# A change to a kernel

A Trainium2 kernel in raw Bass. Each change is traced through the code before it is run; then its result is given, and at the end why.

## The inputs

From the reference program:

~~~python
D_MODEL = 1024
BATCH = 1
SEQ = 1024
DEPTH = 2
N_MIXERS = 2
N_RET_LAYERS = (DEPTH + N_MIXERS - 1) // N_MIXERS
N_NA_LAYERS = DEPTH // N_MIXERS
MIX_WIDTH = D_MODEL
MEM_LEN = 256
MEM_HEADS = 4
MEM_WIDTH = D_MODEL // 4
MEM_HEAD_DIM = MEM_WIDTH // MEM_HEADS
TOK_WIDTH = MIX_WIDTH - MEM_WIDTH
RET_HEADS = 6
RET_HEAD_DIM = TOK_WIDTH // RET_HEADS
RET_CHUNK = 128
RET_ROPE_BASE = 10000.0
GN_EPS = 1e-5
NA_HEADS = 12
NA_HEAD_DIM = TOK_WIDTH // NA_HEADS
GRID_W = 64
NA_WIN_R = 8
NA_WIN_C = 16
NA_QB = 16
NA_KB = 32
FFN_HIDDEN = ((8 * D_MODEL + 3 * 256 - 1) // (3 * 256)) * 256
EPS = 1e-6
kernel_name = "hybrid_retention_natten_memory_encoder"
_drawn_inputs = setup_inputs
def setup_inputs(seed: int = 0) -> dict:
    key = jax.random.key(seed)
    ks = jax.random.split(key, 16)
    f32 = jnp.float32
    x = jax.random.normal(ks[0], (BATCH, SEQ, D_MODEL), f32)
    mem = jax.random.normal(ks[1], (BATCH, MEM_LEN, D_MODEL), f32)
    norm_g = 1.0 + 0.02 * jax.random.normal(ks[2], (DEPTH, 4, D_MODEL), f32)
    mem_norm_g = 1.0 + 0.02 * jax.random.normal(ks[3], (D_MODEL,), f32)
    mem_w_kv = jax.random.normal(ks[4], (D_MODEL, 2 * MEM_WIDTH), f32) * D_MODEL ** -0.5
    ret_w_in = jax.random.normal(ks[5], (N_RET_LAYERS, D_MODEL, 4 * TOK_WIDTH + MEM_WIDTH), f32) * D_MODEL ** -0.5
    ret_w_out = jax.random.normal(ks[6], (N_RET_LAYERS, MIX_WIDTH, D_MODEL), f32) * MIX_WIDTH ** -0.5
    ret_gn_g = 1.0 + 0.02 * jax.random.normal(ks[7], (N_RET_LAYERS, TOK_WIDTH), f32)
    ret_gn_b = 0.02 * jax.random.normal(ks[8], (N_RET_LAYERS, TOK_WIDTH), f32)
    base = jnp.log(-jnp.log(1.0 - 2.0 ** (-5.0 - jnp.arange(RET_HEADS, dtype=f32))))
    ret_decay = base[None, None, :] + 0.05 * jax.random.normal(ks[9], (N_RET_LAYERS, 2, RET_HEADS), f32)
    na_w_in = jax.random.normal(ks[10], (N_NA_LAYERS, D_MODEL, 3 * TOK_WIDTH + MEM_WIDTH), f32) * D_MODEL ** -0.5
    na_w_out = jax.random.normal(ks[11], (N_NA_LAYERS, MIX_WIDTH, D_MODEL), f32) * MIX_WIDTH ** -0.5
    na_rpb = 0.1 * jax.random.normal(ks[12], (N_NA_LAYERS, NA_HEADS, 2 * NA_WIN_R - 1, 2 * NA_WIN_C - 1), f32)
    ffn_w_in = jax.random.normal(ks[13], (DEPTH, D_MODEL, 2 * FFN_HIDDEN), f32) * D_MODEL ** -0.5
    ffn_w_out = jax.random.normal(ks[14], (DEPTH, FFN_HIDDEN, D_MODEL), f32) * FFN_HIDDEN ** -0.5
    return {"x": x, "mem": mem, "norm_g": norm_g, "mem_norm_g": mem_norm_g, "mem_w_kv": mem_w_kv,
            "ret_w_in": ret_w_in, "ret_w_out": ret_w_out, "ret_gn_g": ret_gn_g, "ret_gn_b": ret_gn_b,
            "ret_decay": ret_decay, "na_w_in": na_w_in, "na_w_out": na_w_out, "na_rpb": na_rpb,
            "ffn_w_in": ffn_w_in, "ffn_w_out": ffn_w_out}
def setup_inputs(seed=0):
    import zlib
    import numpy as np
    out = dict(_drawn_inputs(seed))
    spreads = {}
    factors = {'mem_norm_g': 8.0, 'ret_gn_g': 12.435, 'ret_gn_b': 26.221, 'na_rpb': 25.409}
    for name, (base, spread) in spreads.items():
        noise = np.random.default_rng([zlib.crc32(name.encode()), seed]).standard_normal(out[name].shape)
        drawn = base * np.exp(spread * noise) if base else spread * noise
        out[name] = __import__('jax').numpy.asarray(drawn.astype(out[name].dtype))
    for name, factor in factors.items():
        out[name] = (out[name] * factor).astype(out[name].dtype)
    return out
~~~

## The kernel

This version passes the check below. Parts that the changes do not touch are left out, as marked.

~~~python
import numpy as np
from contextlib import ExitStack
import concourse.bass as bass
from concourse import mybir
P = 128
D = 1024
KD = D // P
SEQ = 1024
HALF = SEQ // 2
TT = HALF // P
MEM = 256
RH = 6
HP = 6
ROWS, GW = 16, 64
WR, WC = 8, 16
# ... lines 16 to 19 left out
QC, KC, KR = 32, 40, 9
OFFS = 2 * WR - 2
BIASW = KC + 8
V_ROWS = (0, 3, 6, 2, 5, 8, 4, 7, 10, 9, 12, 11, 14)
RPB_PAD = 64
# ... lines 25 to 34 left out
def unit_rows():
    rows, at = [], 0
    for count, times, phase in ((4, 1, "mem"), (4 * RH + 2, 1, "ret"), (KD, 2, "out"),
                                (3 * HP + 2, 1, "na"), (KD, 2, "out")):
        for _ in range(times):
            rows += list(range(at, at + count))
        at += count
    return rows
# ... lines 43 to 59 left out
def trunk_program(nc, wpack, w1, w2, x, mem, gains, gain_rows, gn, decay, rpb, ropes, decay_consts, na_masks, ident_c, out):
# ... lines 61 to 63 left out
    AX = mybir.AxisListType
# ... lines 65 to 74 left out
    KB = 1024
    base = (nc.sbuf_base + 31) // 32 * 32
    def at(name, shape, dt, off):
        return nc.alloc_sbuf_tensor_at(name, shape, dt, offset=base + off)
# ... lines 79 to 81 left out
    SM = 36 * KB
# ... lines 83 to 92 left out
    negmax = at("negmax", [P, 4, 2], F32, SM + 1920)
# ... lines 94 to 100 left out
    maxraw = at("maxraw", [P, 4, 2], F32, SM + 2400)
# ... lines 102 to 104 left out
    Z = SM + 3 * KB
    Y = at("Y", [P, TT, D], F32, Z)
# ... lines 107 to 113 left out
    X = Z + 38 * KB
    aT = at("aT", [P, 2, 2, KD, HALF], F32R, X)
    catf = at("catf", [P, KD, SEQ], F32, X)
    catT = at("catT", [P, 2, 2, KD, HALF], F32R, X + 32 * KB)
    OPS = at("OPS", [P, SLOTS, 2, HALF], F32R, 12 * KB)
    OPX = at("OPX", [P, 2, 2, HALF], F32R, X + 104 * KB)
    AOP = at("AOP", [P, 7, 2, 4, HALF], F32R, X)
    S3R = at("S3R", [P, 4, HALF], F32, X + 40 * KB)
    RAWA = at("RAWA", [P, 2, 4, HALF], F32, X + 48 * KB)
    RAWB = at("RAWB", [P, 4, HALF], F32, X + 64 * KB)
    S2R = at("S2R", [P, 4, HALF], F32, X + 72 * KB)
    S1R = at("S1R", [P, 4, HALF], F32, X + 88 * KB)
    TW = at("TW", [P, 4, HALF], F32, X + 112 * KB)
    s1 = at("s1", [P, HALF], F32, X + 120 * KB)
    u2 = at("u2", [P, HALF], F32, X + 122 * KB)
    up1 = at("up1", [P, HALF], F32, X + 124 * KB)
    sg0 = at("sg0", [P, HALF], F32, X + 126 * KB)
    sg1 = at("sg1", [P, HALF], F32, X + 128 * KB)
# ... lines 132 to 134 left out
    BW = at("BW", [P, 5, K2, HALF], F32, X)
    Y1 = at("Y1", [P, TT, D], F32, X + 112 * KB)
    Yb = at("Yb", [P, TT, D], F32, X + 96 * KB)
    W = X + 64 * KB
    W += 6 * KB
    bdK = at("bdK", [P, 2, 2 * MEM], F32, W + 53 * KB)
    memV = at("memV", [P, 2, 2 * P], F32, W + 57 * KB)
    MQ = at("MQ", [P, 2, SEQ], F32, Z + 16 * KB)
    SB = at("SB", [P, 3, 512], F32, Z + 24 * KB)
# ... lines 144 to 158 left out
    mvT = at("mvT", [P, 2, MEM], F32, W + 17 * KB)
    qpair = at("qpair", [P, 2, ROWS, 2 * QC], F32, W)
    TRswap = at("TRswap", [P, OFFS, BIASW], F32, W + 8 * KB)
    TB = at("TB", [P, 2, 2, OFFS, KC], F32, W + 16 * KB)
    nmask = at("nmask", [P, 2 * 2 * KC + KR], F32, W + 25 * KB)
    vTn = at("vTn", [P, 2, ROWS * KC], F32, W + 25 * KB + 768)
    TI = at("TI", [P, 2, 2, KR, KC], F32, W + 30 * KB + 768)
    Vc = at("Vc", [P, 2 * len(V_ROWS), P], F32, W + 36 * KB + 512)
    TR = at("TR", [P, OFFS, BIASW], F32, W + 49 * KB + 512)
    with ExitStack() as ctx:
        PS = ctx.enter_context(nc.psum_tensor("PS", [P, 8, 512], F32))
# ... lines 170 to 202 left out
        s_mm, s_add, s_exp, s_nrm, s_tr, pt_ev, pv, o_ev = (
            sem(n) for n in ("s_mm", "s_add", "s_exp", "s_nrm", "s_tr", "pt_ev", "pv", "o_ev"))
        vn_tr, vn_a, vn_d = sem("vn_tr"), sem("vn_a"), sem("vn_d")
        rpb_st, tb_ld, tb_m, tb_rdy, nmask_ld = (
            sem("rpb_st"), sem("tb_ld"), sem("tb_m"), sem("tb_rdy"), sem("nmask_ld"))
        d_own, p_own, a_own = sem("d_own"), sem("p_own"), sem("a_own")
# ... lines 209 to 239 left out
            return Hb[:, xi, :] if xi < 2 else Yb[:, xi - 2, :] if xi < 6 else Y[:, xi - 6, :]
        GAIN = [4, 0, 0, 1, 1, 2, 2, 3, 3]
        U_OUT = [U_OUT0, U_OUT1]
        U_IN = [U_RET, U_NA]
        N_IN = [4 * RH + 2, 3 * HP + 2]
        R_ROW = 32
        R_END = [16, R_ROW + HP * ROWS]
        RUN_A0 = (0, 16, 0, 0)
        RUN_A1 = (16, 16, 0, 8)
        def o_count(r):
            return r if r <= R_ROW else R_ROW + (r - R_ROW) // 4
        DIRECT = (7, 15)
        def stored(c):
            return 16 * len([b for b in range(c % 2, c + 1, 2) if b not in DIRECT])
        def unit_bank(n):
# ... lines 255 to 260 stand in the diff
            first = min(max(2 * j - WR // 2, 0), ROWS - WR)
            return first, WR if edge else KR, 2 * j, t % 2
        def chunks(t):
            first, n, _, w = window(t)
            return [(2 * V_ROWS.index(first + r) + w, KC * min(3, n - r)) for r in range(0, n, 3)]
        PIECES = 3 * KD
        AHEAD, EARLY = 3, 5
        def pieces_at(t, total, steps, early=0):
            left = total - early
            return range(early + left * t // steps, early + left * (t + 1) // steps) if t < steps else range(0)
        def units_done(t, total, steps, early=0):
            return [u for u in range(total // KD) if KD * u + KD - 1 in pieces_at(t, total, steps, early)]
        def steps(run):
            return run[1] + 3
        LAST = ROWS + 4
        def w_slot(n):
# ... lines 277 to 346 left out
        def _(sp):
# ... lines 348 to 412 left out
            def cat_back(l, th, tiles):
                cols = slice(HALF * th, HALF * th + HALF)
                sp.wait_ge(*USED[U_OUT[l] - 1])
                for k in tiles:
                    sp.wait_ge(oc_st[k % 2], stored(8 * l + k))
                    sp.dma_start(catf[:, k, cols], cat_dram[l, k, :, cols]).then_inc(cat_ld[th][k], 16)
# ... lines 419 to 463 left out
            def ffn(l):
                first = len(W1_EARLY)
                for m in range(first - 1, first + 1):
                    load_w1(l, m)
                for j in range(KH):
                    for m in (first + 2 * j + 1, first + 2 * j + 2):
# ... lines 470 to 521 left out
            for first in (0, RPB_PAD + rpb_n):
                sp.dma_start(bass.AP(rpb_dram, first, [[8, 8], [1, 8]]),
# ... lines 524 to 527 left out
            sp.dma_start(memkv_dram[:, 0:1024], bdK[:, :, :].rearrange("p a c -> p (a c)")).then_inc(mkv_st, 16)
# ... lines 529 to 548 left out
            def load_bias(hp):
                if hp:
                    sp.wait_ge(tb_rdy, hp)
                for g in range(2):
                    for p in range(2):
                        first = RPB_PAD + (2 * hp + g) * 465 + 31 * (1 - p) - 24
                        src = bass.AP(rpb_dram, first, [[1, QC], [31, OFFS], [1, BIASW]])
                        for half, dst in ((g, TR), (1 - g, TRswap)):
                            at_p = 2 * QC * half + QC * p
# ... lines 558 to 562 left out
            sp.dma_start(bdK[:, :, :].rearrange("p a c -> p (a c)"), memkv_dram[:, 0:1024]).then_inc(mkv_ld, 16)
# ... lines 564 to 588 left out
        def _(pool):
            done = [0]
            own = [0]
            def link(ins):
                own[0] += 1
                ins.then_inc(p_own, 1)
                pool.wait_ge(p_own, own[0])
# ... lines 596 to 603 left out
            def inv_rms(col, ready, need, signal):
                pool.wait_ge(ready, need)
                link(pool.tensor_scalar(msq[:, col:col + 1], sumsq[:, col:col + 1], 1.0, 1e-6, ALU.mult, ALU.add))
# ... lines 607 to 610 left out
            def post_factor(s, th, i):
# ... lines 612 to 617 left out
                link(pool.tensor_tensor(msq[:, N_T + e:N_T + e + 1], sumsq[:, N_T + e:N_T + e + 1],
                                        halfsq[:, col:col + 1], ALU.add))
                pool.tensor_tensor(rstd[:, N_T + e:N_T + e + 1], msq[:, N_T + e:N_T + e + 1], minus_half[:, 0:1], ALU.pow)\
                    .then_inc(post_rs, 1)
            def first_halves(s, th):
                col = half_sum(s, th, 0)
                pool.wait_ge(y_half, halves(s, th, TT - 1))
                link(pool.tensor_scalar(halfsq[:, col:col + TT], halfsq[:, col:col + TT], 1e-6, None, ALU.add))
# ... lines 626 to 639 left out
            def combine(l, j, p):
# ... lines 641 to 648 left out
                lo, hi = slice(0, HALF), slice(HALF, 2 * HALF)
# ... lines 650 to 721 left out
            pool.memset(bdK[:, :, :], 0.0).then_inc(zer, 1)
# ... lines 723 to 736 left out
            for h in range(RH + 1):
# ... lines 738 to 741 left out
                if h:
# ... lines 743 to 745 left out
                    for d in range(2):
                        ins = pool.tensor_tensor(qfb[:, d, :].rearrange("p (a c) -> p a c", a=8),
                                                 qT[:, (h - 1) % 2, :].rearrange("p (a c) -> p a c", a=8),
                                                 QD[:, d, h - 1:h, :].to_broadcast([P, 8, P]), ALU.mult)
# ... lines 750 to 752 left out
                    link(pool.tensor_scalar(gvar[:, :], mv[:, :, 1], 1.0, 1e-5, ALU.mult, ALU.add))
# ... lines 754 to 760 left out
            def mask_bias(hp):
                pool.wait_ge(tb_ld, 128 * (hp + 1))
                if hp >= 2:
                    pool.wait_ge(s_add, R_ROW + ROWS * (hp - 1))
                for w in range(2):
                    t = TB[:, hp % 2, w, :, :]
                    mul, add = (nmask[:, (2 * w + i) * KC:(2 * w + i + 1) * KC].rearrange("p (a c) -> p a c", a=1)
                                .to_broadcast([P, OFFS, KC]) for i in range(2))
                    link(pool.tensor_tensor(t, (TR, TRswap)[w][:, :, 8 - 8 * w:8 - 8 * w + KC], mul, ALU.mult))
                    link(pool.tensor_tensor(t, t, add, ALU.add))
                    rows = nmask[:, 4 * KC:4 * KC + KR].rearrange("p (a c) -> p a c", c=1).to_broadcast([P, KR, KC])
                    ins = pool.tensor_tensor(TI[:, hp % 2, w, :, :], t[:, 2:2 + KR, :], rows, ALU.add)
                    if w == 0:
                        link(ins)
                ins.then_inc(tb_rdy, 1)
# ... lines 776 to 785 left out
        def _(act):
# ... lines 787 to 799 left out
            def square(src, total, ready, need, signal):
# ... lines 801 to 805 left out
                act.activation(junk[n % 2][:, 0:src.shape[1]], src, ACT.Square, scale=1.0 / 32, accum_out=total).then_inc(signal, 1)
# ... lines 807 to 810 left out
            def turn(t, part=range(KD)):
                width = MEM if t == 0 else HALF
# ... lines 813 to 817 left out
                for k in part:
# ... lines 819 to 824 left out
                    bank = turn_bank(t, k)
                    dst = aT[:, th, 0, k, 0:width]
                    if t in (3, 7):
                        act.activation(RAWA[:, k // 4, k % 4, :], PS[:, bank, :], ACT.Copy, scale=gT[:, GAIN[t], k:k + 1])
                        dst = AOP[:, k // 4, 0, k % 4, :]
                    act.activation(dst, PS[:, bank, 0:width], ACT.Copy,
                                   scale=gT[:, GAIN[t], k:k + 1]).then_inc(a_hi, 1)
            def post_square(s, th, half, i):
                bank = PS[:, (D0[s // 2] if half else 4 - D0[s // 2]) + i, :]
                need = 16 * (s // 2) + 8 * th + 4 * half + i + 1
                if half:
                    square(bank, total(N_T + 8 * s + 4 * th + i), y_done, need, y_sq)
                else:
                    col = half_sum(s, th, i)
                    square(bank, halfsq[:, col:col + 1], y_done, need, y_half)
# ... lines 840 to 1002 left out
                        pre_square(s, 0, q - 62)
                    if 68 <= q < 72:
                        col = half_sum(s, 1, q - 68)
                        square(Y1[:, q - 68, HALF:D], halfsq[:, col:col + 1], g_ed, 24 * l + 17 + q - 68, y_half)
                    if 72 <= q < 76 and l == 0:
                        turn(5, (2 * q - 144, 2 * q - 143))
                if l == 0:
                    his(U_NA + 1)
                for i in range(TT):
                    square(Y1[:, i, 0:HALF], total(N_T + 8 * s + TT + i), g_ed, 24 * l + 21 + i, y_sq)
                if l == 0:
                    his(U_NA + 2)
                post_out(s, 1)
            def probs(r, is_mem):
                act.wait_ge(s_add, r + 1)
# ... lines 1018 to 1026 stand in the diff
                else:
                    keys = KC * window((r - R_ROW) % ROWS)[1]
                    act.activation(SB[:, r % 3, 0:keys], SB[:, r % 3, 0:keys], ACT.Exp, bias=negmax[:, r % 4, 0:1], scale=-1.0,
                                   accum_out=rowsum[:, r % 4, 0:1]).then_inc(s_exp, 1)
            def take_pt(r):
                act.wait_ge(s_tr, r + 1)
                if r >= 3:
                    act.wait_ge(pv, r - 2)
                if r < R_ROW:
                    parts = [(P, 0, 512)]
                elif window((r - R_ROW) % ROWS)[1] == KR:
                    parts = [(3 * KC, 0, 3 * P)]
                else:
                    parts = [(3 * KC, 0, 2 * P), (2 * KC, 2 * P, 3 * P)]
                for keys, c0, c1 in parts:
                    ins = act.activation(PT[0:keys, r % 3, c0:c1], PS[0:keys, banks(r)[1], c0:c1], ACT.Copy)
# ... lines 1043 to 1048 left out
            def mem_step(run, t):
                r0, tiles = run[:2]
                if t < tiles:
                    probs(r0 + t, True)
                if 0 <= t - 2 < tiles:
                    take_pt(r0 + t - 2)
# ... lines 1055 to 1077 left out
            act.activation(mvT[:, 0, :], PS[:, 0, 0:MEM], ACT.Copy).then_inc(ev_act, 1)
            act.wait_ge(w_used, 4)
            act.activation(mvT[:, 1, :], PS[:, 2, 0:MEM], ACT.Copy).then_inc(ev_act, 1)
# ... lines 1081 to 1086 left out
            take(U_RET, MQ[:, 0, :])
            his(U_RET + 4)
            take(U_RET + 1, MQ[:, 1, :])
# ... lines 1090 to 1122 left out
            for h in range(1, RH + 1):
# ... lines 1124 to 1155 left out
                for b in range(2):
                    ins = act.activation(PS[:, b, :], PS[:, b, :], ACT.Identity,
                                         scale=gnT[:, 0, g:g + 1], bias=gnT[:, 1, g:g + 1])
# ... lines 1159 to 1166 left out
            take(U_NA, MQ[:, 0, :])
            his(U_NA + 4)
            take(U_NA + 1, MQ[:, 1, :])
# ... lines 1170 to 1181 left out
            def take_query_value(hp, i):
# ... lines 1183 to 1186 left out
                if i == 2:
                    act.wait_ge(*USED[n])
                    for th in range(2):
                        for w in range(2):
                            first = (GW - KC) * w
                            ins = act.activation(
                                vTn[:, w, th * ROWS // 2 * KC:(th + 1) * ROWS // 2 * KC].rearrange("p (a c) -> p a c", c=KC),
                                PS[:, 2 * (n % 2) + th, :].rearrange("p (a c) -> p a c", c=GW)[:, :, first:first + KC],
# ... lines 1195 to 1200 left out
            for hp in range(1, HP + 1):
                for i, c in enumerate((0, 16)):
                    act.wait_ge(vn_tr, 4 * hp - 3 + 2 * i)
                    for b in range(2):
                        ins = act.activation(Vc[0:3 * KC, c + 4 * b:c + 4 * b + 4, :].rearrange("p a c -> p (a c)"),
                                             PS[0:3 * KC, 4 + b, :], ACT.Copy)
                    ins.then_inc(vn_a, 1)
                r0 = R_ROW + ROWS * (hp - 1)
# ... lines 1209 to 1211 left out
                for t in range(LAST):
                    if t < ROWS:
                        probs(r0 + t, False)
                    if 0 <= t - 2 < ROWS:
                        take_pt(r0 + t - 2)
# ... lines 1217 to 1226 left out
        def _(dve):
            own = [0]
            place = [None]
            def link(ins):
                own[0] += 1
                ins.then_inc(d_own, 1)
                dve.wait_ge(d_own, own[0])
            def pre(xi, src, dst):
                dve.wait_ge(pre_rs, xi + 1)
                dve.tensor_scalar(dst, src, rstd[:, xi:xi + 1], None, ALU.mult).then_inc(xs, 1)
            def turn(t, part=range(KD)):
                width = MEM if t == 0 else HALF
                th = 1 if t in (2, 6) else 0
                for k in part:
                    bank = turn_bank(t, k)
# ... lines 1242 to 1245 left out
                    dve.scalar_tensor_tensor(out=lo, in0=PS[:, bank, 0:width],
                                             scalar=gT[:, GAIN[t], k:k + 1],
                                             in1=hi.bitcast(F32),
                                             op0=ALU.mult, op1=ALU.subtract).then_inc(a_lo, 1)
            def post_in_tile(s, th, i):
                Yt = y_tiles(s, th)
                dve.wait_ge(y_sq, 8 * s + 4 * th + i + 1)
                dve.tensor_tensor(Yt[:, i, :], Yt[:, i, :], gB[:, :], ALU.mult).then_inc(y_cp, 1)
            def post_half(s, th, half, i):
                cols = slice(HALF * half, HALF * half + HALF)
                if half:
# ... lines 1257 to 1259 left out
                bank = PS[:, (D0[s // 2] if half else 4 - D0[s // 2]) + i, :]
                dve.tensor_tensor(y_tiles(s, th)[:, i, cols], bank, gB[:, cols], ALU.mult).then_inc(y_cp if half else y_late, 1)
            def post_in_late(s, i, half):
                cols = slice(HALF * half, HALF * half + HALF)
                if half:
# ... lines 1265 to 1267 left out
                dve.tensor_tensor(Y1[:, i, cols], Y1[:, i, cols], gB[:, cols], ALU.mult).then_inc(y_late if half else y_cp, 1)
            def post_add(s, th, i):
# ... lines 1270 to 1274 left out
                dve.scalar_tensor_tensor(out=Hb[:, i, :], in0=Yt[:, i, :], scalar=rstd[:, N_T + e:N_T + e + 1],
                                         in1=Hb[:, i, :], op0=ALU.mult, op1=ALU.add).then_inc(h_new, 1)
# ... lines 1277 to 1307 left out
            def turn_second(l):
# ... lines 1309 to 1312 left out
                for k in range(4):
                    dve.wait_ge(r_a, 4 * l + k + 1)
                    ins = dve.scalar_tensor_tensor(out=S1R[:, k, :], in0=PS[:, late_bank(l, k), :], scalar=gT[:, gain, 4 + k:5 + k],
                                                   in1=RAWB[:, k, :], op0=ALU.mult, op1=ALU.add)
# ... lines 1317 to 1327 left out
            def lo_second(l):
                gain = GAIN[4 * l + 4]
                dve.wait_ge(o_used, N_IN_FF * l + 4)
                for k in range(4):
                    ins = dve.scalar_tensor_tensor(out=AOP[:, 6, 1, k, :], in0=PS[:, late_bank(l, k), :],
                                                   scalar=gT[:, gain, 4 + k:5 + k], in1=AOP[:, 6, 0, k, :].bitcast(F32),
                                                   op0=ALU.mult, op1=ALU.subtract)
                ins.then_inc(r_lo, 1)
            def hidden_sum(l, j, p):
# ... lines 1337 to 1344 left out
                dve.tensor_tensor(dst, PS[:, in_bank(l, j, p), :], with_, ALU.add).then_inc(f_ed, 1)
            def hidden_part(l, j, part):
                g, pair = KH * l + j, K2 * l + j // 2
                if part == 0:
# ... lines 1349 to 1352 left out
                    dve.tensor_tensor(HT[:, 2 + j % 2, :], sg0_of(j), up0[:, :], ALU.mult).then_inc(f_h, 1)
                    dve.wait_ge(f_ea, gated(l, j, 2))
                    dve.tensor_tensor(HT[:, j % 2, :], sg1[:, :], up1[:, :], ALU.mult).then_inc(f_h, 1)
                elif part == 1:
# ... lines 1357 to 1360 left out
                    dve.tensor_tensor(HT[:, 4, :], HT[:, 2, :], HT[:, 3, :], ALU.add).then_inc(f_s, 1)
# ... lines 1362 to 1394 left out
            def out_sum(l, turn, part, tiles=range(TT)):
                lo, hi = slice(0, HALF), slice(HALF, D)
                for i in tiles:
                    x, y = PS[:, D0[l] + i, :], PS[:, 4 - D0[l] + i, :]
                    dst, bank, with_ = ((Y1[:, i, hi], x, Y1[:, i, lo]), (Y[:, i, hi], y, Y1[:, i, hi]),
# ... lines 1400 to 1411 left out
                    dve.tensor_tensor(dst, bank, with_, ALU.add).then_inc(g_ed, 1)
# ... lines 1413 to 1418 left out
            def ffn(l):
# ... lines 1420 to 1451 left out
                        out_sum(l, q // K2 - 1, (2, 3, 4)[q // K2 - 4])
                    if q == 59:
                        dve.wait_ge(g_ld, 16 * (s + 1))
                    if 59 <= q < 63:
                        post_in_tile(s, 0, q - 59)
                    if 61 <= q < 65:
                        post_add(s, 0, q - 61)
                    if 64 <= q < 68 and l == 0:
                        post_scale(s, 0, q - 64)
                    if 72 <= q < 76 and l == 0:
                        turn(5, (2 * q - 144, 2 * q - 143))
                    if 69 <= q < 73:
                        post_in_late(s, q - 69, 1)
                for i in range(TT + 1):
                    if i < TT:
                        out_sum(l, 6, 5, (i,))
                    if i:
                        post_in_late(s, i - 1, 0)
                post_out(s, 1)
            def peak(r, is_mem, t=0, hp=0):
                dve.wait_ge(s_mm, r + 1)
                if r >= 4:
# ... lines 1474 to 1481 stand in the diff
                        dve.wait_ge(tb_rdy, hp + 1)
                    if r >= 3:
                        dve.wait_ge(s_tr, r - 2)
                    first, n, row, w = window(t)
                    dr = first - row + WR - 2
                    bias = (TI[:, hp % 2, w, :, :] if n == KR else TB[:, hp % 2, w, dr:dr + WR, :]).rearrange("p a c -> p (a c)")
                    dve.tensor_tensor_reduce(SB[:, r % 3, 0:n * KC], PS[:, bank, 0:n * KC], bias, -1.0, 3.0e38,
                                             ALU.add, ALU.min, negmax[:, r % 4, 0:1]).then_inc(s_add, 1)
            def normalise(r, is_mem):
                dve.wait_ge(s_exp, r + 1)
                n = 2 if is_mem else 1
                link(dve.reciprocal(rowinv[:, r % 4, 0:n], rowsum[:, r % 4, 0:n]))
                w = MEM if is_mem else KC * window((r - R_ROW) % ROWS)[1]
                for g in range(n):
                    part = SB[:, r % 3, w * g:w * g + w]
                    ins = dve.tensor_scalar(part, part, rowinv[:, r % 4, g:g + 1], None, ALU.mult)
                ins.then_inc(s_nrm, 1)
            def output_place(c):
                if c in DIRECT:
                    dve.wait_ge(*USED[U_OUT[c // 8] - 1])
                    return catf[:, c % 8, :]
                if c >= 2:
                    dve.wait_ge(oc_st[c % 2], stored(c - 2))
                return OC[:, c % 2, :]
            def mem_step(run, t):
                r0, tiles, _, c0 = run
                q = t - 4
                if 0 <= q < tiles:
                    r, i = r0 + q, q % 8
                    if i == 0:
                        place[0] = output_place(c0 + q // 8)
                    if i % 2:
                        dve.wait_ge(pv, r + 1)
                        dve.tensor_copy(place[0][:, (i - 1) * P:(i + 1) * P], PS[:, banks(r)[2], 0:2 * P]).then_inc(o_ev, 2)
                    if i == 7:
                        dve.wait_ge(o_ev, o_count(r + 1))
                        dve.engine_nop().then_inc(oc_rdy, 1)
                if t < tiles:
                    peak(r0 + t, True)
                if 0 <= t - 1 < tiles:
                    normalise(r0 + t - 1, True)
            def cat_split(l, pieces):
                for piece in pieces:
                    th, k = piece // KD, piece % KD
                    dve.wait_ge(cat_hi, 16 * l + piece + 1)
                    dve.tensor_tensor(catT[:, th, 1, k, :], catf[:, k, HALF * th:HALF * th + HALF],
                                      catT[:, th, 0, k, :].bitcast(F32), ALU.subtract).then_inc(cat_lo, 1)
            def rotate(n, dst, parts=range(4)):
                dve.wait_ge(*USED[n])
                for part in parts:
                    th = part // 2
                    cols = slice(HALF * th, HALF * th + HALF)
                    src = PS[:, unit_bank(n) + th, :]
                    if part % 2 == 0:
                        dve.tensor_tensor(dst[:, cols], src, ropeC[:, cols], ALU.mult)
                        link(dve.tensor_tensor(rtmp[0:64, :], src[64:128, :], ropeS[64:128, cols], ALU.mult))
                    else:
                        link(dve.tensor_tensor(rtmp[64:128, :], src[0:64, :], ropeS[0:64, cols], ALU.mult))
                        ins = dve.tensor_tensor(dst[:, cols], dst[:, cols], rtmp[:, :], ALU.add)
                        if th == 0:
                            link(ins)
# ... lines 1543 to 1549 left out
            def memory_keys(n):
                dve.wait_ge(*USED[n])
                for g in range(2):
                    ins = dve.tensor_copy(bdK[64 * g:64 * g + 64, n, MEM * g:MEM * g + MEM],
                                          PS[64 * g:64 * g + 64, 2 * n, 0:MEM])
# ... lines 1555 to 1570 left out
            def decays(t):
                if t == 2:
                    dve.wait_ge(dec_e, 1)
                    link(dve.tensor_scalar(lg[:, :, :].rearrange("p a c -> p (a c)"), lgb[:, :], -1.0, None, ALU.mult))
                    dve.wait_ge(zer, 2)
                    dve.wait_ge(rpb_st, 48)
                    for d in range(2):
                        ins = dve.tensor_scalar(kprod[:, d, :], lg[:, d, :], colc[:, d:d + 1], None, ALU.mult)
                    ins.then_inc(dec_rdy, 1)
                if t == 3:
                    dve.wait_ge(dec_e, 2)
                    link(dve.tensor_scalar(kdec[:, :, :], kdec[:, :, :], float(P) ** -0.5, None, ALU.mult))
                if 4 <= t < 4 + RH:
                    h = t - 4
                    dve.wait_ge(dec_e, 4 + h)
                    dve.tensor_tensor(dexp[:, 0, :], dexp[:, 0, :], dconst[:, 2, :], ALU.mult)
                    link(dve.tensor_tensor(dexp[:, 1, :], dexp[:, 1, :], dconst[:, 3, :], ALU.mult))
                    dve.tensor_tensor(DM[:, h, :], dexp[:, 0, :], dexp[:, 1, :], ALU.add).then_inc(dec_rdy, 1)
# ... lines 1589 to 1593 left out
            def values(h):
# ... lines 1595 to 1599 left out
                for b in range(2):
                    ins = dve.tensor_tensor(ST[:, 4 * b:4 * b + 4, :], PS[:, b, :].rearrange("p (a c) -> p a c", a=4),
                                            DM[:, h - 1:h, :].to_broadcast([P, 4, P]), ALU.mult)
                ins.then_inc(st_rdy, 1)
            def scan(h, beside=None):
                g = h - 1
                dve.wait_ge(kv_mm, h)
                def kv(c, d):
                    bank = (2, 3, 0, 1)[c // 2]
                    return PS[:, bank, 256 * (c % 2) + P * d:256 * (c % 2) + P * d + P]
                for c in range(7):
                    dve.scalar_tensor_tensor(out=states[:, c + 1, 0, :], in0=states[:, c, 0, :],
                                             scalar=cdec[:, 0, g:g + 1], in1=kv(c, 0), op0=ALU.mult, op1=ALU.add)
                    b = 7 - c
                    ins = dve.scalar_tensor_tensor(out=states[:, b - 1, 1, :], in0=states[:, b, 1, :],
                                                   scalar=cdec[:, 1, g:g + 1], in1=kv(b, 1),
                                                   op0=ALU.mult, op1=ALU.add)
                    if c < 6:
                        link(ins)
# ... lines 1619 to 1621 left out
            def group_norm(h, beside=None):
# ... lines 1623 to 1625 left out
                link(ins)
# ... lines 1627 to 1632 left out
                for c in range(8):
                    ins = dve.tensor_scalar(ST[:, c, :], PS[:, 2 + c // 4, (c % 4) * P:(c % 4 + 1) * P],
                                            mv[:, c, 0:1], grstd[:, c:c + 1], ALU.subtract, ALU.mult)
                ins.then_inc(yn_rdy, 1)
            def gated_values(h):
# ... lines 1638 to 1642 left out
                for b in range(2):
                    cols = slice(HALF * b, HALF * b + HALF)
                    ins = dve.tensor_tensor(dst[:, cols], OC[:, c % 2, cols], PS[:, b, :], ALU.mult)
# ... lines 1646 to 1689 left out
            for hp in range(1, HP + 1):
                dve.wait_ge(vn_tr, 4 * hp - 2)
                for b in range(2):
                    ins = dve.tensor_copy(Vc[0:3 * KC, 8 + 4 * b:8 + 4 * b + 4, :].rearrange("p a c -> p (a c)"),
                                          PS[0:3 * KC, 6 + b, :])
                ins.then_inc(vn_d, 1)
                dve.wait_ge(vn_tr, 4 * hp)
                dve.tensor_copy(Vc[0:2 * KC, 24:26, :].rearrange("p a c -> p (a c)"), PS[0:2 * KC, 6, 0:2 * P]).then_inc(vn_d, 1)
                g = hp - 1
                r0 = R_ROW + ROWS * g
                if hp == HP:
                    cat_split(1, range(1))
                for t in range(LAST):
                    q = t - 4
                    if 0 <= q < ROWS and q % 4 == 3:
                        if q == 3:
                            place[0] = output_place(9 + hp)
                        dve.wait_ge(pv, r0 + q + 1)
                        for w in range(2):
                            ins = dve.tensor_copy(
                                place[0][:, (q - 3) * GW:(q + 1) * GW]
                                .rearrange("q (j p w c) -> q w j p c", p=2, w=2, c=QC)[:, w, :, :, :],
                                PS[:, 7, 0:4 * GW].rearrange("q (j w p c) -> q w j p c", w=2, p=2, c=QC)[:, w, :, :, ::-1])
                        ins.then_inc(o_ev, 1)
                        if q == ROWS - 1:
                            dve.wait_ge(o_ev, o_count(r0 + ROWS))
                            dve.engine_nop().then_inc(oc_rdy, 1)
                    if t < ROWS:
                        peak(r0 + t, False, t, g)
                    if 0 <= t - 1 < ROWS:
                        normalise(r0 + t - 1, False)
                    if hp < HP and 1 in units_done(t, PIECES, ROWS, EARLY):
                        take_k(U_NAH + 3 * hp + 1)
                    if hp == HP and t in (2, 5, 8, 11, 14):
                        cat_split(1, [(t + 1) // 3])
            out_phase(1)
            ffn(1)
        @block.tensor
        def _(pe):
            def three(dst, stat, mov, start, stop, onto=False):
                pe.matmul(dst, stat[0], mov[0], start=start, stop=False, skip_group_check=onto)
                pe.matmul(dst, stat[0], mov[1], start=False, stop=False, skip_group_check=onto)
                return pe.matmul(dst, stat[1], mov[0], start=False, stop=stop, skip_group_check=onto)
            def wtile(n, k):
                c = slice(k * P, (k + 1) * P)
                return whi[:, w_slot(n), c], wlo[:, w_slot(n), c]
            def turn(t, free, part=range(KD)):
                if N_TURNS[t] == 4:
# ... lines 1738 to 1800 left out
            def out_rows(l, st, k, tiles=range(TT), free=None):
# ... lines 1802 to 1805 left out
                for i in tiles:
# ... lines 1807 to 1809 left out
                    rows, f = slice(i * P, (i + 1) * P), slice(HALF * (k % 2), HALF * (k % 2) + HALF)
                    ins = three(PS[:, (D0[l] if fh else 4 - D0[l]) + i, :], (catT[:, th, 0, k, rows], catT[:, th, 1, k, rows]),
# ... lines 1812 to 1814 left out
                if k % 2 and tiles[-1] == TT - 1 and USED[n][0] is w_used:
                    ins.then_inc(w_used, 1)
            def out_unit(l, st, u, tiles=range(TT), free=None):
                out_rows(l, st, 2 * u, tiles, free)
                out_rows(l, st, 2 * u + 1, tiles)
# ... lines 1820 to 1822 left out
            def turn_second(l, part, tiles=range(TT)):
                t = 4 * l + 4
                if part == 0 and tiles[0] == 0:
                    pe.wait_ge(y_cp, 16 * l + 2 * TT)
                for i in tiles if part == 0 else ():
# ... lines 1828 to 1839 left out
            def in_product(l, q):
# ... lines 1841 to 1865 left out
                for k in range(4):
                    if j == 0 and p in "12":
                        pe.wait_ge(a_lo, a_before(4 * l + 3) + KD)
                    c = slice(k * P, (k + 1) * P)
# ... lines 1870 to 1873 left out
            def out_product(l, q, tiles=range(TT)):
# ... lines 1875 to 1878 left out
                for i in tiles:
# ... lines 1880 to 1887 left out
                    c = slice(i * P, (i + 1) * P)
# ... lines 1889 to 1893 left out
                if tiles[-1] == TT - 1:
# ... lines 1895 to 1912 left out
            def out_project(l):
                def second(i):
                    if l == 0:
                        return [(oc_rdy, 8)] if i < 2 else [(yn_rdy, RH)]
                    return [[(s_exp, R_END[1])], [(s_exp, R_END[1])], [(pt_ev, R_END[1])], [(oc_rdy, 16)]][i]
                def third(i):
                    return [(y_late, halves(2 * l, 0, i))]
                def fourth(i):
                    return [(y_cp, 16 * l + i + 1)]
                t = 4 * l + 3
                for k in range(6, KD):
                    out_rows(l, 0, k, range(2 if l == 0 and k == 6 else 0, TT))
                for st, free in ((1, second), (2, third)):
                    for u in range(4):
                        out_unit(l, st, u, free=free)
                def turned_free(k):
                    return [(y_late, halves(2 * l, 1, TT - 1))] if k < 4 else [(a_lo, a_before(t) + k - 3)]
                out_unit(l, 3, 0, free=fourth)
                turn(t, turned_free, range(4))
                out_unit(l, 3, 1)
                turn(t, turned_free, range(4, 8))
# ... lines 1934 to 1948 stand in the diff
                    pe.wait_ge(pt_ev, r)
                width, sizes = P, [P] * 4
                if r >= R_ROW:
                    width, sizes = 3 * KC, [keys for _, keys in chunks((r - R_ROW) % ROWS)]
                for c, keys in enumerate(sizes):
                    ins = pe.transpose(PS[0:keys, banks(r)[1], c * P:(c + 1) * P],
                                       SB[:, r % 3, c * width:c * width + keys], ident[:, :])
                ins.then_inc(s_tr, 1)
# ... lines 1957 to 1965 stand in the diff
                    turn_probs(r0 + t - 2)
                for n, k in fill[2:]:
                    project(n, k)
                last = t - 3
                for q in (last - 1, last) if 0 <= last < tiles and last % 2 else ():
                    r = r0 + q
                    hp = hp0 + q // 8
                    pe.wait_ge(pt_ev, r + 1)
                    if r and r % 2 == 0:
                        pe.wait_ge(o_ev, o_count(r))
                    for kc in range(2):
                        for g in range(2):
                            ins = pe.matmul(PS[64 * g:64 * g + 64, banks(r)[2], (r % 2) * P:(r % 2 + 1) * P],
                                            memV[:, kc, P * hp + 64 * g:P * hp + 64 * g + 64],
                                            PT[:, r % 3, (2 * g + kc) * P:(2 * g + kc + 1) * P],
                                            start=(kc == 0), stop=(kc == 1))
# ... lines 1982 to 1984 left out
            for n in range(4):
# ... lines 1986 to 1988 left out
                for k in range(KD):
                    if n == 0:
                        pe.wait_ge(a_lo, k + 1)
                    ins = three(PS[:, 2 * (n % 2), 0:MEM], wtile(n, k), (aT[:, 0, 0, k, 0:MEM], aT[:, 0, 1, k, 0:MEM]),
# ... lines 1993 to 2011 left out
            def chunk_scores(h):
# ... lines 2013 to 2031 left out
                for c in range(8):
                    cc = slice(c * P, (c + 1) * P)
# ... lines 2034 to 2036 left out
            def chunk_states(h):
                pe.wait_ge(vfb_rdy, h)
                pe.wait_ge(v_rdy, h)
                for c in range(8):
                    if c == 4:
                        pe.wait_ge(st_rdy, h)
                    bank = (2, 3, 0, 1)[c // 2]
                    ins = pe.matmul(PS[:, bank, 256 * (c % 2):256 * (c % 2) + 256], Ktok[:, c, :],
                                    vfb[:, c, :, :].rearrange("p a c -> p (a c)"), start=True, stop=True)
                ins.then_inc(kv_mm, 1)
            def chunk_outputs(h):
                pe.wait_ge(scan_rdy, h)
                pe.wait_ge(qfb_rdy, h)
                for c in range(8):
                    dst = PS[:, 2 + c // 4, (c % 4) * P:(c % 4 + 1) * P]
                    cc = slice(c * P, (c + 1) * P)
# ... lines 2053 to 2061 left out
            for h in range(1, RH):
                n = U_RETH + 4 * h
                if h == 1:
                    pe.wait_ge(s_exp, 16)
# ... lines 2066 to 2099 left out
            for hp in range(1, HP + 1):
                n = U_NAH + 3 * hp
                g = hp - 1
                r0 = R_ROW + ROWS * g
# ... lines 2104 to 2110 left out
                pe.wait_ge(s_exp, r0)
                pe.wait_ge(s_add, r0)
                def turn_values(c, bank):
                    row, keys = V_ROWS[c // 2], KC * min(3, ROWS - V_ROWS[c // 2])
                    return pe.transpose(PS[0:keys, bank, (c % 4) * P:(c % 4 + 1) * P],
                                        vTn[:, c % 2, row * KC:row * KC + keys], ident[:, :])
# ... lines 2117 to 2119 left out
                pe.wait_ge(pt_ev, r0)
                pe.wait_ge(o_ev, o_count(r0))
# ... lines 2122 to 2136 left out
                def pair_scores(t):
                    pe.wait_ge(s_add, r0 + t)
                    for w in range(2):
                        r = r0 + t + w
                        first, rows, _, _ = window(t + w)
                        for b in range(2):
                            half, to = slice(GW * b, GW * b + GW), GW * (b ^ w)
                            keys = kTn[half, g % 2, first * GW:(first + rows) * GW].rearrange("p (a c) -> p a c", c=GW)
                            dst = PS[to:to + GW, banks(r)[0], 0:rows * KC].rearrange("p (a c) -> p a c", a=rows)
                            ins = pe.matmul(dst, qpair[half, g % 2, t + w, :],
                                            keys[:, :, (GW - KC) * w:(GW - KC) * w + KC], start=True, stop=True)
                        ins.then_inc(s_mm, 1)
                def pair_values(t):
                    for w in range(2):
                        r = r0 + t + w
# ... lines 2152 to 2155 left out
                        for c, (place, keys) in enumerate(parts):
                            for b in range(2):
                                half, col = slice(GW * b, GW * b + GW), c * P + GW * (b ^ w)
                                ins = pe.matmul(PS[half, 7, ((t + w) % 4) * GW:((t + w) % 4 + 1) * GW], Vc[0:keys, place, half],
# ... lines 2160 to 2169 left out
                for t in range(0, LAST, 2):
                    if 0 <= t - 3 < ROWS:
                        turn_probs(r0 + t - 3)
# ... lines 2173 to 2177 left out
                    if 0 <= t - 2 < ROWS:
                        if t == 2:
                            pe.wait_ge(vn_d, 2 * hp)
                        turn_probs(r0 + t - 2)
# ... lines 2182 to 2184 left out
def constants():
    half = P // 2
    inv = (np.float32(10000.0) ** (-np.arange(half, dtype=np.float32) / np.float32(half))).astype(np.float32)
# ... lines 2188 to 2193 left out
    rows = [np.maximum(rel, 0), np.maximum(-rel, 0), (rel >= 0) * scale, (rel <= 0) * scale,
            np.broadcast_to(i[None, :] + 1, (P, P)), np.broadcast_to(P - i[None, :], (P, P)),
            np.stack([P - 1 - i, i] + [0 * i] * 6, axis=1)]
    decay_consts = np.concatenate(rows, axis=1).astype(np.float32)
    masks = np.zeros((2, 2, QC, 2 * 2 * KC + KR), dtype=np.float32)
    for w in range(2):
        q = QC * w + np.arange(QC)[::-1, None]
        k = (GW - KC) * w + np.arange(KC)[None, :]
        start = np.clip(q - WC // 2, 0, GW - WC)
        inside = (k >= start) & (k < start + WC)
        masks[:, :, :, 2 * w * KC:(2 * w + 1) * KC] = inside
        masks[:, :, :, (2 * w + 1) * KC:(2 * w + 2) * KC] = np.where(inside, 0, -1e30)
    masks[:, 0, :, 4 * KC + KR - 1] = -1e30
    masks[:, 1, :, 4 * KC] = -1e30
    return ropes, decay_consts, masks.reshape(P, -1), np.eye(P, dtype=np.float32)
def kernel(x, mem, norm_g, mem_norm_g, mem_w_kv, ret_w_in, ret_w_out, ret_gn_g, ret_gn_b, ret_decay,
# ... lines 2210 to 2213 left out
    def tiles(w, *groups):
# ... lines 2215 to 2217 left out
    def rows(w, order):
        return w.reshape(KD, P, 2, HALF)[order].reshape(4, 2, P, 2, HALF).transpose(3, 0, 2, 1, 4).reshape(KD, P, UW)
    tok = RH * P
    ret, na = a["ret_w_in"][0], a["na_w_in"][0]
    wpack = np.concatenate([
        tiles(a["mem_w_kv"], 4),
        tiles(ret[:, 4 * tok:], 2), tiles(ret[:, :4 * tok], 4, RH), rows(a["ret_w_out"][0], [6, 7, 0, 1, 2, 3, 4, 5]),
        tiles(na[:, 3 * tok:], 2), tiles(na[:, :3 * tok], 3, HP), rows(a["na_w_out"][0], [6, 7, 0, 1, 2, 3, 4, 5])])
    w1 = np.stack([tiles(a["ffn_w_in"][l], 2, KH) for l in range(2)])
# ... lines 2227 to 2240 left out
    args = [nc.dram_tensor(k, v.shape, mybir.dt.from_np(v.dtype), kind="ExternalInput").ap() for k, v in arrays.items()]
# ... lines 2242 to 2245 left out
~~~

## The check

Each version is built for the chip and then run in the instruction-level simulator with its race detector on. The run must end, and the outputs must be finite and agree with the reference within bounds. A version can fail by a data race, a semaphore race, a deadlock, NaN or inf, wrong values, a read of memory that it has not written, or a refusal by the build. The simulator fills memory that was never written with NaN and refuses most reads of bytes that still belong to an earlier tile.

## Change 1, to the kernel above

~~~diff
--- before.py
+++ after.py
@@ -255,6 +255,8 @@
             return 2 * (n % 2) + (4 if U_RETH + 4 <= n < U_OUT0 else 0)
         def banks(r):
             return 4 + r % 2, 6, 7
+        def memory_scores(r):
+            return PS[:, 4:6, MEM * (r % 2):MEM * (r % 2) + MEM]
         def window(t):
             j = t // 2
             edge = j < WR // 4 or j >= (ROWS - WR // 2) // 2
@@ -1018,9 +1020,8 @@
                 if is_mem:
                     if r >= 3:
                         act.wait_ge(s_tr, r - 2)
-                    bank = banks(r)[0]
                     for g in range(2):
-                        ins = act.activation(SB[:, r % 3, MEM * g:MEM * g + MEM], PS[:, bank, MEM * g:MEM * g + MEM],
+                        ins = act.activation(SB[:, r % 3, MEM * g:MEM * g + MEM], memory_scores(r)[:, g, :],
                                              ACT.Exp, bias=negmax[:, r % 4, g:g + 1], scale=0.125,
                                              accum_out=rowsum[:, r % 4, g:g + 1])
                     ins.then_inc(s_exp, 1)
@@ -1474,8 +1475,7 @@
                     dve.wait_ge(s_exp, r - 3)
                 bank = banks(r)[0]
                 if is_mem:
-                    link(dve.tensor_reduce(maxraw[:, r % 4, :], PS[:, bank, :].rearrange("p (g c) -> p g c", g=2),
-                                           AX.X, ALU.max))
+                    link(dve.tensor_reduce(maxraw[:, r % 4, :], memory_scores(r), AX.X, ALU.max))
                     dve.tensor_scalar(negmax[:, r % 4, :], maxraw[:, r % 4, :], -0.125, None, ALU.mult).then_inc(s_add, 1)
                 else:
                     if t == 0:
@@ -1934,15 +1934,17 @@
                 for i in range(TT):
                     out_unit(l, 3, 2, (i,))
                     out_unit(l, 3, 3, (i,))
-            def scores(r, stat, mov):
-                if r >= 2:
-                    pe.wait_ge(s_add, r - 1)
-                    pe.wait_ge(s_exp, r - 1)
-                dst = PS[:, banks(r)[0], :]
-                if len(mov.shape) == 3:
-                    rows, cols = mov.shape[1:]
-                    dst = PS[:, banks(r)[0], 0:rows * cols].rearrange("p (a c) -> p a c", a=rows)
-                pe.matmul(dst, stat, mov, start=True, stop=True).then_inc(s_mm, 1)
+            def head_scores(r, tok, hp):
+                if r:
+                    pe.wait_ge(s_add, r)
+                    pe.wait_ge(s_exp, r)
+                for w in range(2):
+                    cols = slice((tok + w) * P, (tok + w + 1) * P)
+                    for g in range(2):
+                        half = slice(64 * g, 64 * g + 64)
+                        ins = pe.matmul(memory_scores(r + w)[:, g, :], MQ[half, hp, cols],
+                                        bdK[half, hp, MEM * g:MEM * g + MEM], start=True, stop=True)
+                    ins.then_inc(s_mm, 1)
             def turn_probs(r):
                 pe.wait_ge(s_nrm, r + 1)
                 if r:
@@ -1957,9 +1959,8 @@
             def mem_step(run, t, fill=()):
                 r0, tiles, hp0 = run[:3]
                 fill = list(fill)
-                if t < tiles:
-                    hp, i = hp0 + t // 8, t % 8
-                    scores(r0 + t, MQ[:, hp, i * P:(i + 1) * P], bdK[:, hp, :])
+                if t < tiles and t % 2 == 0:
+                    head_scores(r0 + t, t % 8, hp0 + t // 8)
                 for n, k in fill[:2]:
                     project(n, k)
                 if 0 <= t - 2 < tiles:
~~~

### Trace

1. Hunks in order.
   - Hunk 1 adds `memory_scores(r)`: banks 4 and 5, columns 256*(r%2) to 256*(r%2)+255, seen as [P, 2, 256].
   - Hunk 2: in `probs`, the ScalarE Exp reads `memory_scores(r)[:, g, :]`, which is bank 4+g, in place of bank 4+r%2.
   - Hunk 3: in `peak`, the VectorE `tensor_reduce` reads both banks through `memory_scores(r)` into `maxraw[:, r % 4, :]`.
   - Hunk 4: `scores` becomes `head_scores`. Four matmuls with 64 contraction rows cover two tiles; waits are on `s_add` and `s_exp`, with one `s_mm` increment per tile.
   - Hunk 5: `mem_step` on TensorE calls it on even t with `r0 + t, t % 8, hp0 + t // 8`.

2. Does each tile get the same numbers? `memory_keys` writes `bdK[64 * g:64 * g + 64, n, MEM * g:MEM * g + MEM]`, and `pool.memset(bdK[:, :, :], 0.0)` leaves the rest zero. The old product contracted 128 rows, with the other head's rows contributing zero in each 256-column half. The new one contracts only rows 64g to 64g+63 against columns 256g to 256g+255, so the value per head is the same. `MQ[half, hp, cols]` is [64, 128], the moving operand is [64, 256] and the output is [128, 256]. The shapes agree.

3. Are the indices right? RUN_A0 has r0=0, 16 tiles, hp0=0. At t=0, tok is 0 and tiles 0 and 1 are produced. At t=6, tok is 6 and columns 768 to 1023 are used. At t=8, tok is 0 and hp is 1. At t=14, tok is 6, hp is 1 and tiles 14 and 15 are produced. An even start never crosses a head pair. RUN_A1 has r0=16, which is even, so r%2 equals t%2. All indices stay in range.

4. Are the operands legal? Both halves start at partition 0 or 64, the same for stationary and moving. Each output is 256 fp32, 1 KiB, inside one bank. The reduce input has one PSUM tensor, [P, 2, 256] with a 512-element middle step, which moves within the partition from bank 4 to bank 5. It reduces to [P, 2], matching `maxraw[:, r % 4, :]`. Nothing here gives the build a reason to refuse.

5. Do the two row tiles write one bank at once? Row tile 0 (g=0) always targets bank 4, and row tile 1 (g=1) always targets bank 5. The Trainium skill's PSUM page forbids different row tiles in one bank at the same time; here each bank belongs to one row tile. The `start=True` of tile r+1 clears bits over the whole bank, but tile r is a finished single matmul with nothing left to accumulate. No wrong sum arises.

6. Can the stronger waits hang? `head_scores(r)` needs `s_add` and `s_exp` at r, so tiles up to r-1 must be finished.
   - At r=2, `probs(1, True)` has no `s_tr` wait.
   - At r=4, tile 3's Exp needs `s_tr` at 1, which `turn_probs(0)` gives at t=2.
   - At r=14, tile 13's Exp needs `s_tr` at 11, so `turn_probs(10)`, issued at t=12. That in turn needs `s_nrm` at 11, from VectorE step 11.
   - Before VectorE reaches `peak(13)`, step 13 copies q=9 after `pv` at 10. TensorE gives this at t=12 (last=9), ahead of t=14.

   `turn_probs(r)` always sits two steps behind, so the chain moves forward. At r0=16 the waits want 16, which run A0 supplies in full. No deadlock shows.

7. Is the overwrite of tile r-2's columns safe? Before tile r writes, both `s_add` and `s_exp` have reached r, so every read of tiles r-2 and r-1 in banks 4 and 5 is complete. At the entry of a pair nobody reads these banks. The question moves to what happens inside the pair.

8. Inside the pair, at r=0: the w=0 trip issues matmuls into bank 4 columns 0-255 and bank 5 columns 0-255, and the second one carries `.then_inc(s_mm, 1)`, giving s_mm=1. The w=1 trip then issues matmuls into bank 4 columns 256-511 and bank 5 columns 256-511, with no wait between. VectorE runs `peak(0, True)`: `dve.wait_ge(s_mm, r + 1)` passes at 1, and the reduce reads columns 0-255 of banks 4 and 5 on all 128 partitions. TensorE is writing the same two banks on the same quadrants for tile 1. Does anything hold the writes back? The only waits in `head_scores` are under `if r:` before the loop; for r=0 even those are absent. The read and the write are unordered.

9. Do disjoint columns rescue it? The PSUM page of the Trainium skill says a TensorE write and a VectorE or ScalarE access to one bank and quadrant collide even at disjoint columns; hardware does not arbitrate, and software must guard by bank. All four quadrants are involved here, since both the output and the read span 128 partitions. The old layout put tile 0 in bank 4 and tile 1 in bank 5 by `4 + r % 2`, so a write of tile 1 never touched the bank that tile 0 was read from. The new layout removes exactly that separation.

10. A middle pair, r=8: `s_add` and `s_exp` at 8 release it. After tile 8's matmuls s_mm=9, `peak(8)` may start, and tile 9's two matmuls write banks 4 and 5 meanwhile. The last pair, r=30, behaves the same. `peak(r)` needs `s_exp` only at r-3, which is already met, so it delays nothing.

11. A second overlap, ScalarE against VectorE: `probs(0, True)` waits `s_add` at 1 and reads banks 4 and 5. VectorE goes on to `peak(1, True)`, whose `s_mm` need of 2 is met, before `normalise(0, True)`. Its reduce reads banks 4 and 5 with no wait on `s_exp` for tile 0. Two readers on one bank and quadrant also collide by the same page. Formerly they were on banks 4 and 5 respectively.

12. Remaining places. `pair_scores` for r of 32 and up keeps `banks(r)[0]`, and the lines `pe.wait_ge(s_exp, r0)` and `pe.wait_ge(s_add, r0)` order it after the memory tiles. The retention heads wait `s_exp` at 16 before taking banks 4 and up. Some lines of the run loops are left out, but they cannot add a wait between the w=0 and w=1 trips, which are printed whole.

13. Weighing: values, indices, shapes and progress hold. The fault met first is the unordered pair in banks 4 and 5: tile r+1's matmuls against the VectorE reduce of tile r, from r=0 on, followed by the Exp of tile r against the reduce of tile r+1. The remaining doubt is only whether the detector judges by bank or by bytes, since the columns are disjoint. The forecast is a PSUM bank conflict in the first memory pair.

Verdict before the run: it fails with a data race (chance of passing: 10 in 100).

### Result

The version failed with a data race.

~~~text
PsumBankConflict: PSUM bank conflict (core 0): DVE READ(PS) and the earlier PE WRITE(PS) both use PSUM bank 4, partitions 0-31, and nothing orders them: the earlier instruction is PE instruction #279 and engine DVE is only synchronized with PE instructions through #278.
Prior Instruction I-12585 :  PE Matmult out=[dt.float32@PS_set+2304:[[4096, 128], [1, 256]]] in=[dt.float32@bdK_106_set:[[1024, 64], [1, 256]], dt.float32@MQ_108_set+128:[[2048, 64], [1, 128]]] start_tensor_calc=True stop_tensor_calc=True tile_size=(64, 128) tile_position=(0, 0) 
Current Instruction I-7762 : DVE TensorReduce wait:S[s_mm]>=1 out=[dt.float32@maxraw_70_set:[[8, 128], [1, 2]]] in=[dt.float32@PS_set+2048:[[4096, 128], [512, 2], [1, 256]]] op=AluOpType.max axis=AxisListType.X  update:S[d_own]++1
~~~

## Trying a fix

Step 8 found it: Matmult #279, writing PS+2304 from MQ+128, is tile 1's first product; `s_mm` >= 1 orders the reduce only through #278. The repair must count both tiles and also cure step 11's overlap: the next `peak` must follow the current Exp.

~~~diff
--- before.py
+++ after.py
@@ -1471,5 +1471,7 @@
                 post_out(s, 1)
             def peak(r, is_mem, t=0, hp=0):
-                dve.wait_ge(s_mm, r + 1)
+                dve.wait_ge(s_mm, r + 2 - r % 2 if is_mem else r + 1)
+                if is_mem and r % 2:
+                    dve.wait_ge(s_exp, r)
                 if r >= 4:
                     dve.wait_ge(s_exp, r - 3)
~~~

An even memory tile's reduce now waits for all four matmuls; an odd one also waits for the preceding Exp. The next pair already waits for both Exps. Exp r-1 needs `s_tr` only at r-3, supplied from normalise r-4, so no wait cycle shows, and semaphore totals stay. The remaining risk is an earlier user of bank 5 in left-out lines, since each run's first tile now touches it too. Chance of passing: 85 in 100.

The patched version passed the check.

The run confirms that the two added waits together pass; neither was tried alone, so the need for the `s_exp` wait rests on the code, and the patched version was not run on a chip. The patch cures the fault. It gives up the overlap of one tile's reduce with its partner's matmuls and of an odd tile's reduce with the preceding Exp, but keeps the 64-row pairs. No other printed place needs mending.

## Why change 1 failed

The deciding rule is that two engines on one bank and quadrant must be ordered, even on disjoint columns. It comes from the PSUM page of the Trainium skill. Before the change `PS[:, banks(r)[0], :]` gave adjacent tiles different banks, and a bank was rewritten only after `s_add` and `s_exp` covered its last tile. A chip would be harmed if the accesses overlap: that page gives error 1004 and wrong read data.

The trace in hindsight. Steps 8 and 9 decided it, and both hold. The result settles step 13's doubt: the detector judges by bank, not by bytes. Step 11's second fault, Exp of tile 0 against the reduce of tile 1, is real by the printed waits, but no run shows it alone; the patched version orders that pair by making an odd tile's `peak` wait for `s_exp` at r. Step 6 leans on the unprinted `pv` increment, and step 12 on partly left-out loops; the patched version's run agrees that `head_scores` does not hang.

To carry over. When PSUM scores are re-laid so that successive tiles share banks, check that the producer's next writes to those banks are ordered against the first tile's reader: either the reader's wait covers those writes, or the producer waits for the read before it issues them. Count by bank and quadrant, not by columns. Then check the second reader against the first one's next read.
